# PSUM bank assignment for the first sum-of-squares job of a layer, against the MoE write-back banks of the layer before

A Trainium2 kernel in raw Bass, reviewed for correctness before it was run.

## The reference

~~~python
import jax, jax.numpy as jnp
from jax import lax
import numpy as np
D_MODEL = 1024
BATCH = 1
SEQ = 128
DEPTH = 2
DEC_BATCH = 1
DEC_SEQ = 256
PAST_LEN = 128
GRID_W = 64
D_CONV = 512
CONV_K = 31
N_HEADS = 8
QK_NOPE = 64
QK_ROPE = 32
QK_DIM = QK_NOPE + QK_ROPE
V_DIM = 64
Q_LORA = 256
KV_LORA = 128
N_GROUPS = 4
EXPERTS_PER_GROUP = 4
N_EXPERTS = N_GROUPS * EXPERTS_PER_GROUP
TOP_K_IN_GROUP = 2
D_EXPERT = 256
ROPE_BASE = 10000.0
Q_BLOCK = 128
EPS = 1e-6
IN_W = 2 * D_CONV + Q_LORA + KV_LORA + QK_ROPE + 2 * D_MODEL
kernel_name = 'hybrid_conv_mla_hmoe_diffusion_step'
def rms_norm(x, g):
    xf = x.astype(jnp.float32)
    y = xf * lax.rsqrt(jnp.mean(xf * xf, axis=-1, keepdims=True) + EPS)
    return (y * g.astype(jnp.float32)).astype(x.dtype)
def layer_norm(x, g, b):
    xf = x.astype(jnp.float32)
    mu = jnp.mean(xf, axis=-1, keepdims=True)
    var = jnp.mean(jnp.square(xf - mu), axis=-1, keepdims=True)
    y = (xf - mu) * lax.rsqrt(var + EPS)
    return (y * g.astype(jnp.float32) + b.astype(jnp.float32)).astype(x.dtype)
def axial_rope(x, rows, cols):
    half = QK_ROPE // 2
    nf = half // 2
    freqs = ROPE_BASE ** (-jnp.arange(nf, dtype=jnp.float32) / nf)
    def rot(xa, pos):
        ang = pos.astype(jnp.float32)[:, None] * freqs
        cos = jnp.cos(ang)[:, None, :]
        sin = jnp.sin(ang)[:, None, :]
        xf = xa.astype(jnp.float32)
        x1, x2 = xf[..., :nf], xf[..., nf:]
        return jnp.concatenate([x1 * cos - x2 * sin, x2 * cos + x1 * sin], axis=-1)
    out = jnp.concatenate([rot(x[..., :half], rows), rot(x[..., half:], cols)], axis=-1)
    return out.astype(x.dtype)
def rope_heads(x, rows, cols):
    return jnp.concatenate([x[..., :QK_NOPE], axial_rope(x[..., QK_NOPE:], rows, cols)], axis=-1)
def adaln(c_vec, w_ada, b_ada):
    mod = jax.nn.silu(c_vec) @ w_ada + b_ada
    return jnp.split(mod[:, None, :], 6, axis=-1)
def split_projection(proj):
    i0 = 2 * D_CONV
    i1 = i0 + Q_LORA
    i2 = i1 + KV_LORA
    i3 = i2 + QK_ROPE
    return proj[..., :i0], proj[..., i0:i1], proj[..., i1:i2], proj[..., i2:i3], proj[..., i3:]
def conv_module(conv_in, w_dw, b_dw, ln_g, ln_b, w_pw2):
    a, b = jnp.split(conv_in, 2, axis=-1)
    u = a * jax.nn.sigmoid(b)
    u = lax.conv_general_dilated(
        u, w_dw[:, None, :], window_strides=(1,), padding=[(CONV_K // 2, CONV_K // 2)],
        dimension_numbers=('NWC', 'WIO', 'NWC'), feature_group_count=D_CONV) + b_dw
    u = jax.nn.silu(layer_norm(u, ln_g, ln_b))
    return u @ w_pw2
def mla_queries(q_lat, q_lora_g, w_uq, q_norm_g):
    cq = rms_norm(q_lat, q_lora_g)
    q = (cq @ w_uq).reshape(cq.shape[0], cq.shape[1], N_HEADS, QK_DIM)
    return rms_norm(q, q_norm_g)
def mla_keys_values(ckv, krope, w_ukv, k_norm_g):
    bsz, length = ckv.shape[0], ckv.shape[1]
    kv = (ckv @ w_ukv).reshape(bsz, length, N_HEADS, QK_NOPE + V_DIM)
    k_nope, v = kv[..., :QK_NOPE], kv[..., QK_NOPE:]
    k_pe = jnp.broadcast_to(krope[:, :, None, :], (bsz, length, N_HEADS, QK_ROPE))
    k = rms_norm(jnp.concatenate([k_nope, k_pe], axis=-1), k_norm_g)
    return k, v
def attend(q, k, v):
    bsz, s = q.shape[0], q.shape[1]
    nb = s // Q_BLOCK
    qb = q.reshape(bsz, nb, Q_BLOCK, N_HEADS, QK_DIM).transpose(1, 0, 2, 3, 4)
    scale = QK_DIM ** -0.5
    def block(qi):
        sc = jnp.einsum('bqhd,bkhd->bhqk', qi, k).astype(jnp.float32) * scale
        p = jax.nn.softmax(sc, axis=-1).astype(v.dtype)
        return jnp.einsum('bhqk,bkhv->bqhv', p, v)
    o = lax.map(block, qb)
    return o.transpose(1, 0, 2, 3, 4).reshape(bsz, s, N_HEADS * V_DIM)
def hier_moe(h, w_group, b_group, w_expert, b_expert, w1, w3, w2):
    bsz, s, d = h.shape
    t = h.reshape(-1, d)
    g_logits = (t @ w_group + b_group).astype(jnp.float32)
    g_prob = jax.nn.softmax(g_logits, axis=-1)
    g_idx = jnp.argmax(g_logits, axis=-1)
    g_w = jnp.take_along_axis(g_prob, g_idx[:, None], axis=-1)
    e_logits = (t @ w_expert + b_expert).astype(jnp.float32).reshape(-1, N_GROUPS, EXPERTS_PER_GROUP)
    e_sel = jnp.take_along_axis(e_logits, g_idx[:, None, None], axis=1)[:, 0]
    e_prob = jax.nn.softmax(e_sel, axis=-1)
    top_v, top_i = lax.top_k(e_prob, TOP_K_IN_GROUP)
    top_v = top_v / jnp.sum(top_v, axis=-1, keepdims=True)
    ids = g_idx[:, None] * EXPERTS_PER_GROUP + top_i
    comb = jnp.sum(jax.nn.one_hot(ids, N_EXPERTS, dtype=jnp.float32) * (g_w * top_v)[..., None], axis=1)
    hid = jax.nn.silu(jnp.einsum('td,edf->tef', t, w1)) * jnp.einsum('td,edf->tef', t, w3)
    hid = hid * comb.astype(hid.dtype)[..., None]
    y = jnp.einsum('tef,efd->td', hid, w2)
    return y.reshape(bsz, s, d)
def trunk_layer(x, c_vec, lp, ctx_cache, pos):
    shift1, scale1, gate1, shift2, scale2, gate2 = adaln(c_vec, lp['w_ada'], lp['b_ada'])
    h = rms_norm(x, lp['norm1']) * (1 + scale1) + shift1
    conv_in, q_lat, kv_lat, k_rope, gates = split_projection(h @ lp['w_in'])
    conv_out = conv_module(conv_in, lp['conv_dw'], lp['conv_dw_b'], lp['conv_ln_g'], lp['conv_ln_b'], lp['w_pw2'])
    q = mla_queries(q_lat, lp['q_lora_norm'], lp['w_uq'], lp['q_norm'])
    ckv = rms_norm(kv_lat, lp['kv_lora_norm'])
    k, v = mla_keys_values(ckv, k_rope, lp['w_ukv'], lp['k_norm'])
    if ctx_cache is not None:
        rows, cols = pos
        q = rope_heads(q, rows, cols)
        k = rope_heads(k, rows, cols)
        k_ctx, v_ctx = mla_keys_values(ctx_cache[0], ctx_cache[1], lp['w_ukv'], lp['k_norm'])
        k = jnp.concatenate([k, k_ctx], axis=1)
        v = jnp.concatenate([v, v_ctx], axis=1)
    att = attend(q, k, v) @ lp['w_o']
    g_conv, g_att = jnp.split(jax.nn.sigmoid(gates), 2, axis=-1)
    x = x + gate1 * ((g_conv * conv_out + g_att * att) @ lp['w_out'])
    h2 = rms_norm(x, lp['norm2']) * (1 + scale2) + shift2
    x = x + gate2 * hier_moe(h2, lp['w_group'], lp['b_group'], lp['w_expert'], lp['b_expert'],
                             lp['w1'], lp['w3'], lp['w2'])
    return x, ckv, k_rope
def setup_inputs(seed: int = 0) -> dict:
    key = jax.random.key(seed)
    ks = jax.random.split(key, 32)
    def nrm(k, shape, scale=1.0):
        return jax.random.normal(k, shape, dtype=jnp.float32) * scale
    L = DEPTH
    return {
        'x_prompt': nrm(ks[0], (BATCH, SEQ, D_MODEL)),
        'x_sample': nrm(ks[1], (DEC_BATCH, DEC_SEQ, D_MODEL)),
        'cache_ckv': nrm(ks[2], (DEC_BATCH, DEPTH, PAST_LEN, KV_LORA)),
        'cache_krope': nrm(ks[3], (DEC_BATCH, DEPTH, PAST_LEN, QK_ROPE)),
        'c': nrm(ks[4], (DEC_BATCH, D_MODEL)),
        'c_ctx': nrm(ks[5], (D_MODEL,)),
        'w_ada': nrm(ks[6], (L, D_MODEL, 6 * D_MODEL), 0.5 * D_MODEL ** -0.5),
        'b_ada': nrm(ks[7], (L, 6 * D_MODEL), 0.01),
        'norm1': 1.0 + nrm(ks[8], (L, D_MODEL), 0.01),
        'w_in': nrm(ks[9], (L, D_MODEL, IN_W), D_MODEL ** -0.5),
        'q_lora_norm': 1.0 + nrm(ks[10], (L, Q_LORA), 0.01),
        'w_uq': nrm(ks[11], (L, Q_LORA, N_HEADS * QK_DIM), Q_LORA ** -0.5),
        'kv_lora_norm': 1.0 + nrm(ks[12], (L, KV_LORA), 0.01),
        'w_ukv': nrm(ks[13], (L, KV_LORA, N_HEADS * (QK_NOPE + V_DIM)), KV_LORA ** -0.5),
        'q_norm': 1.0 + nrm(ks[14], (L, QK_DIM), 0.01),
        'k_norm': 1.0 + nrm(ks[15], (L, QK_DIM), 0.01),
        'w_o': nrm(ks[16], (L, N_HEADS * V_DIM, D_MODEL), (N_HEADS * V_DIM) ** -0.5),
        'conv_dw': nrm(ks[17], (L, CONV_K, D_CONV), CONV_K ** -0.5),
        'conv_dw_b': nrm(ks[18], (L, D_CONV), 0.01),
        'conv_ln_g': 1.0 + nrm(ks[19], (L, D_CONV), 0.01),
        'conv_ln_b': nrm(ks[20], (L, D_CONV), 0.01),
        'w_pw2': nrm(ks[21], (L, D_CONV, D_MODEL), D_CONV ** -0.5),
        'w_out': nrm(ks[22], (L, D_MODEL, D_MODEL), D_MODEL ** -0.5),
        'norm2': 1.0 + nrm(ks[23], (L, D_MODEL), 0.01),
        'w_group': nrm(ks[24], (L, D_MODEL, N_GROUPS), D_MODEL ** -0.5),
        'b_group': nrm(ks[25], (L, N_GROUPS), 0.01),
        'w_expert': nrm(ks[26], (L, D_MODEL, N_EXPERTS), D_MODEL ** -0.5),
        'b_expert': nrm(ks[27], (L, N_EXPERTS), 0.01),
        'w1': nrm(ks[28], (L, N_EXPERTS, D_MODEL, D_EXPERT), D_MODEL ** -0.5),
        'w3': nrm(ks[29], (L, N_EXPERTS, D_MODEL, D_EXPERT), D_MODEL ** -0.5),
        'w2': nrm(ks[30], (L, N_EXPERTS, D_EXPERT, D_MODEL), D_EXPERT ** -0.5),
    }
def reference(x_prompt, x_sample, cache_ckv, cache_krope, c, c_ctx, w_ada, b_ada, norm1, w_in,
              q_lora_norm, w_uq, kv_lora_norm, w_ukv, q_norm, k_norm, w_o, conv_dw, conv_dw_b,
              conv_ln_g, conv_ln_b, w_pw2, w_out, norm2, w_group, b_group, w_expert, b_expert,
              w1, w3, w2):
    n_lat = x_sample.shape[1]
    n_rows = n_lat // GRID_W
    rows = jnp.repeat(jnp.arange(n_rows, dtype=jnp.int32), GRID_W)
    cols = jnp.tile(jnp.arange(GRID_W, dtype=jnp.int32), n_rows)
    c_ctx_vec = c_ctx[None, :]
    xp, xs = x_prompt, x_sample
    ckv_list, krope_list = [], []
    for l in range(DEPTH):
        lp = {
            'w_ada': w_ada[l], 'b_ada': b_ada[l], 'norm1': norm1[l], 'w_in': w_in[l],
            'q_lora_norm': q_lora_norm[l], 'w_uq': w_uq[l], 'kv_lora_norm': kv_lora_norm[l],
            'w_ukv': w_ukv[l], 'q_norm': q_norm[l], 'k_norm': k_norm[l], 'w_o': w_o[l],
            'conv_dw': conv_dw[l], 'conv_dw_b': conv_dw_b[l], 'conv_ln_g': conv_ln_g[l],
            'conv_ln_b': conv_ln_b[l], 'w_pw2': w_pw2[l], 'w_out': w_out[l], 'norm2': norm2[l],
            'w_group': w_group[l], 'b_group': b_group[l], 'w_expert': w_expert[l],
            'b_expert': b_expert[l], 'w1': w1[l], 'w3': w3[l], 'w2': w2[l],
        }
        xp, ckv_l, krope_l = trunk_layer(xp, c_ctx_vec, lp, None, None)
        ckv_list.append(ckv_l)
        krope_list.append(krope_l)
        xs, _, _ = trunk_layer(xs, c, lp, (cache_ckv[:, l], cache_krope[:, l]), (rows, cols))
    new_ckv = jnp.stack(ckv_list, axis=1)
    new_krope = jnp.stack(krope_list, axis=1)
    return (xp, xs, new_ckv, new_krope)
_drawn_inputs = setup_inputs
def setup_inputs(seed=0):
    import zlib
    import numpy as np
    out = dict(_drawn_inputs(seed))
    spreads = {}
    factors = {'cache_ckv': 4.982,
     'cache_krope': 8.0,
     'b_ada': 4.073,
     'norm1': 5.854,
     'q_lora_norm': 8.0,
     'kv_lora_norm': 5.912,
     'q_norm': 8.0,
     'k_norm': 8.0,
     'conv_dw_b': 8.0,
     'conv_ln_g': 8.0,
     'conv_ln_b': 8.0,
     'norm2': 5.724,
     'b_group': 8.0,
     'b_expert': 6.672}
    for name, (base, spread) in spreads.items():
        noise = np.random.default_rng([zlib.crc32(name.encode()), seed]).standard_normal(out[name].shape)
        drawn = base * np.exp(spread * noise) if base else spread * noise
        out[name] = __import__('jax').numpy.asarray(drawn.astype(out[name].dtype))
    for name, factor in factors.items():
        out[name] = (out[name] * factor).astype(out[name].dtype)
    return out
~~~

## The kernel before

This version failed with a data race:

~~~text
PsumBankConflict: PSUM bank conflict (core 0): DVE READ(ps) and the earlier PE WRITE(ps) both use PSUM bank 0, partitions 0-31, and nothing orders them: the earlier instruction is PE instruction #2531 and engine DVE is only synchronized with PE instructions through #2518. Two engines may not access one 2048-byte PSUM bank within the same 32-partition quadrant at the same time, reads included and whether or not their bytes overlap (here partitions 0-127 on PE and 0-127 on DVE): the bank is one single-ported RAM per partition and the hardware does not arbitrate. On trn2 the NEFF runs to completion and NRT reports TRAINIUM_NC_ERROR_TYPE_PSUM_COLLISION (NRT_EXEC_COMPLETED_WITH_ERR, code 1004), a colliding read can return corrupted data and a colliding Activation or DVE write is mostly dropped; measured for every pairing of a PE write, an Activation read or write and a DVE read or write in one block, clean across quadrants and across banks. Order the two with a semaphore wait, or put them on different banks. (neuron-cc's scheduler fences such pairs, in a pass concourse does not run; Tile serializes the accesses to each PSUM bank.)
Prior Instruction I-4470 :  PE Matmult wait:S[sq_ready]>=17 out=[dt.float32@ps_set:[[4096, 128], [1, 384]]] in=[dt.float32@gates_73_set:[[6144, 128], [1, 384]], dt.float32@const_52_set+128:[[628, 128], [1, 128]]] start_tensor_calc=True stop_tensor_calc=False tile_size=(128, 128) tile_position=(0, 0) 
[cut]
~~~

Parts that the change does not touch are left out, as marked.

~~~python
from contextlib import ExitStack
import numpy as np
import concourse.bass as bass
from concourse import mybir
F32 = mybir.dt.float32
I32 = mybir.dt.int32
F32R = mybir.dt.float32r
ALU = mybir.AluOpType
ACT = mybir.ActivationFunctionType
AX_X = mybir.AxisListType.X
P = 128
LAYERS = 2
D = 1024
KD = D // P
CTX, LAT, PAST = 128, 256, 128
TOK = CTX + LAT
TT = TOK // P
KEYS = TOK + PAST
KT = KEYS // P
GRID_W = 64
DC = 512
KC = DC // P
TAPS = 31
HALF = TAPS // 2
H, NOPE, ROPE, VD = 8, 64, 32, 64
QK = NOPE + ROPE
NF = ROPE // 4
QL, KVL = 256, 128
LAT_W = QL + KVL + ROPE
SMALL = 296
GROUPS, EPG = 4, 4
EXPERTS = GROUPS * EPG
FE = 256
EPS = 1e-6
U_CTX = HALF
U_LAT = HALF + CTX + HALF
U_W = U_LAT + LAT + HALF
Z_W = U_W - 2 * HALF
Z_LAT = CTX + HALF
UNIT = 2048
SLOTS = 6
ADA_UNITS = 6 * D * KD // UNIT
ADA_FIRST = 2 * D * KD // UNIT
ADA_COLS = UNIT // KD
FIRST_STEPS = ADA_FIRST // 2
GATE_ADAS = [(1, 2, 2, 2, 2, 2, 1, 1), (1,) * KD]
ADA_AHEAD = 5
LAT_ADA = 3
SQUARES_ALONE = KD - 2
ADA_BANK = 7
COND_AT = 32 - 2
NEXT_WOUT = (1, 1, 2, 0)
def pre_stream(l):
    ada = iter([("ada", n) for n in range(ADA_FIRST, ADA_UNITS)])
    if l == 0:
        out = []
        for b in range(FIRST_STEPS):
            out += [("first", b), ("first", FIRST_STEPS + b)]
            if b < 2:
                out.append(("lat", b))
        out.append(("glu", 0))
        for c in range(1, KC):
            out += [("glu", c), next(ada)]
        out += [("uq", 0), ("ukv", 0)]
    else:
        out = [("lat", 0)] + [next(ada) for _ in range(ADA_AHEAD)] + [("lat", 1), next(ada)]
        out += [("glu", 0), ("glu", 1), ("glu", 2), next(ada), ("glu", 3), next(ada)]
        out += [("uq", 0), ("ukv", 0)]
    for c in range(KD):
        out += [("gate", c)] + [next(ada) for _ in range(GATE_ADAS[l][c])]
    nxt = iter(range(ADA_FIRST))
    for name in ("wo", "pw2"):
        for c in range(2):
            out += [(name, c), ("next", next(nxt))]
    for c in range(4):
        out.append(("wout", c))
        out += [("next", next(nxt)) for _ in range(NEXT_WOUT[c])]
    assert not list(nxt)
    return out
PRE = [[e for e in pre_stream(l) if l < LAYERS - 1 or e[0] != "next"] for l in range(LAYERS)]
PRE_AT = [{e: n for n, e in enumerate(units)} for units in PRE]
PRE_UNITS = [len(units) for units in PRE]
PRE_BASE = [sum(PRE_UNITS[:l]) for l in range(LAYERS + 1)]
PAIR = 2
PAIRS = GROUPS // PAIR
PAIR_EXPERTS = PAIR * EPG
PAIR_UNITS = 3 * PAIR_EXPERTS
SPLIT = [e for e in PRE[0] if e[0] in ("lat", "glu", "gate", "wo", "pw2", "wout")]
SPLIT_AT = {e: n for n, e in enumerate(SPLIT)}
PRE_SPLITS = len(SPLIT)
EARLY_SPLITS = SPLIT_AT[("wo", 0)]
MOE_PLACES = 4
def place_of(n):
    if SPLIT_AT[("gate", 0)] <= n < EARLY_SPLITS:
        return (n - SPLIT_AT[("gate", 0)]) % 2
    return (n - EARLY_SPLITS + 2) % 3 if n >= EARLY_SPLITS else n % 3
def pair_stream():
    out = [("up", 0, 0), ("up", 0, 1)]
    for e in range(PAIR_EXPERTS - 1):
        out += [("up", e + 1, 0), ("up", e + 1, 1), ("down", e, 0)]
    return out + [("down", PAIR_EXPERTS - 1, 0)]
STREAM = pair_stream()
STREAM_AT = {e: n for n, e in enumerate(STREAM)}
_FIELDS = [("b_ada", 48), ("norm1", KD), ("norm2", KD), ("dw", KC * TAPS), ("dw_b", KC), ("ln_g", KC),
           ("ln_b", KC), ("q_lora", QL // P), ("kv_lora", 1), ("q_norm", QK), ("k_norm", QK),
           ("route_b", GROUPS + EXPERTS), ("route_w", KD * (GROUPS + EXPERTS)),
           ("cache_ckv", PAST), ("cache_kr", ROPE)]
FIELD = {}
NPAR = 0
for _n, _w in _FIELDS:
    FIELD[_n] = (NPAR, NPAR + _w)
    NPAR += _w
NR = GROUPS + EXPERTS
C_ID, C_ONE, C_TRI, C_SLOT, C_FOLD, C_ROPE, C_ORD, C_ADA = 0, 128, 256, 384, 512, 544, 544 + 64, 544 + 68
NCONST = C_ADA + 16
CONV_DIAG = 2 * KD - 3
CONV_PARTS = KD
QUAD = 32
QUADS = P // QUAD
CONV_GLU = [0, 8, 8, 10]
CONV_GATES = [12, 6, 6, 6, 6, 6, 6, 9]
BACK_BANKS = (2, 3, 6, 7, 0, 1, 4, 5)
BACK_EARLY = 3
QUARTERS = 4
def pair_steps(last):
    out = [("split", 3), ("split", 4), ("gate", 0), ("split", 5), ("turn", 0), ("split", 6)]
    for e in range(1, PAIR_EXPERTS - 1):
        out += [("gate", e), ("split", 3 * e + 4)]
        if e == EPG:
            out += [("sum", 0), ("sum", 1)]
        out += [("split", 3 * e + 5), ("turn", e)]
        if e == 2:
            out.append(("places", 0))
        out.append(("split", 3 * e + 6))
    out += [("gate", PAIR_EXPERTS - 1), ("split", PAIR_UNITS + 1), ("turn", PAIR_EXPERTS - 1)]
    out += [("gather", 0), ("gather", 1), ("split", PAIR_UNITS + 2), ("sum", 2), ("sum", 3), ("gather", 2),
            ("gather", 3), ("weights", 0)]
    return [(kind, n) for kind, n in out
            if not last or kind not in ("gather", "weights") and not (kind == "split" and n >= PAIR_UNITS)]
def adas_after(l, kind, c):
    n = PRE_AT[l][(kind, c)] + 1
    out = []
    while n < PRE_UNITS[l] and PRE[l][n][0] in ("ada", "next"):
        out.append(PRE[l][n])
        n += 1
    return out
LATT_AFTER = 2
HROW_EARLY = 5
SHIFT_ROWS = 32
SCORES = H * TT
TURN_LAG = 4
WEIGH_LAG = 6
STEPS = SCORES + WEIGH_LAG
PROBS = 7
TURNED = 4
SCORE_BANKS = (0, 1, 2)
TURN_BANKS = (3, 4, ADA_BANK)
WO_AHEAD = {SCORES: 0, SCORES + 2: 1, SCORES + 4: 2, STEPS - 1: 3}
def score_of(i):
    p, t, a = i // (2 * TT), i % (2 * TT) // 2, i % 2
    return 2 * p + a, t
def attention_steps():
    out = []
    for i in range(STEPS):
        if i < SCORES:
            out.append(("scores", i))
        if 0 <= i - TURN_LAG < SCORES:
            out.append(("turn", i - TURN_LAG))
        n = i - WEIGH_LAG
        if n >= 0 and n % 2:
            out.append(("weigh", n // 2))
        if i in WO_AHEAD:
            out.append(("wo", WO_AHEAD[i]))
    return out
def pre_jobs():
    jobs = []
    def add(name, index, taker, bank=None):
        if bank is None:
            bank = add.next
            add.next = (add.next + 1) % add.banks
        jobs.append((name, index, bank, taker))
    add.next, add.banks = 0, ADA_BANK
    add("ss", 0, "act")
    for t in range(TT):
        add("lat", t, "dve", 4 + t)
    for c in range(KC):
        add("glu_a", c, "dve")
        add("glu_b", c, "act")
        if c == LATT_AFTER:
            for n in range(3):
                add("latT", n, "dve")
    for j in range(QUADS):
        add("cpart", j, "act")
    for j in range(2 * TT):
        add("q", j, "act")
    for t in range(KT):
        add("k", t, "act")
        add("v", t, "act")
    add("csum", 0, "act")
    for c in range(KD):
        add("gate", 2 * c, "act")
        add("gate", 2 * c + 1, "act")
    add("mean", 0, "dve")
    for h in range(H):
        add("qT", h, "act")
    add("var", 0, "act")
    for h in range(H):
        add("kT", h, "act")
    for kind, n in attention_steps():
        if kind == "scores":
            add("s", n, "act", SCORE_BANKS[n % 3])
        elif kind == "turn":
            add("pT", n, "act" if n % 2 else "dve", TURN_BANKS[n % 3])
        elif kind == "weigh" and n % TT == TT - 1:
            add("oT", n // TT, "dve", 5 + n // TT % 2)
    add.next, add.banks = 0, ADA_BANK
    for c in range(KD):
        add("wo", c, "dve")
    add("srow", 0, "act")
    for c in range(KD):
        add("pw2", c, "dve")
    for c in range(KD):
        add("wout", c, "dve", c % 2)
        if 2 <= c < HROW_EARLY + 2:
            add("hrow", c - 2, "dve", 5 + c % 2)
    add("lrow", 0, "act", 2)
    add("ss", 1, "act", 3)
    add("lg", 0, "dve", 4)
    for c in range(HROW_EARLY, KD):
        add("hrow", c, "dve", 5 + c % 2 if c < KD - 1 else 0)
    add("rank", 0, "dve", 3)
    return jobs
JOBS = pre_jobs()
JOB = {(n, i): k for k, (n, i, _, _) in enumerate(JOBS)}
FULL_JOBS = [j for j in JOBS if j[0] != "o"]
FULL = {(n, i): k for k, (n, i, _, _) in enumerate(FULL_JOBS)}
TAKEN = {}
for _who in ("act", "dve"):
    for _k, (_n, _i, _, _) in enumerate([j for j in JOBS if j[3] == _who]):
        TAKEN[(_n, _i)] = (_who, _k)
ADA_PARTS = {"ada": (ADA_FIRST, ADA_UNITS), "next": (0, ADA_FIRST)}
def batches_before(l, kind):
    return FIRST_STEPS + 2 * l + (0 if kind == "ada" else 1)
N_TAKEN = {who: sum(j[3] == who for j in JOBS) for who in ("act", "dve")}
def build(nc, wpre, wmoe, x0, cond, par_in, const_in, x_out, ckv_out, kr_out):
    ctx = ExitStack()
    with ctx:
        def sem(name):
            return ctx.enter_context(nc.semaphore(name))
        def up32(n):
            return (n + 31) // 32 * 32
        where = [up32(nc.sbuf_base)]
        names = set()
        def place(name, n, dt=F32, at=None):
            assert name not in names
            names.add(name)
            if at is None:
                at = region(n)
            return nc.alloc_sbuf_tensor_at(name, [P, n], dt, offset=at)[:, :]
        def region(n):
            at = where[0]
            where[0] = up32(at + 4 * n)
            return at
        def v3(a, c):
            return a.rearrange("p (c n) -> p c n", c=c)
        ring = place("ring", SLOTS * UNIT)
        x = v3(place("x", KD * TOK), KD)
        par = place("par", NPAR)
        const = place("const", NCONST)
        cond_sb = v3(place("cond_sb", KD * 2), KD)
        condp = v3(place("condp", KD * (2 * COND_AT + 2)), KD)
        ada_rows_at = region(ADA_COLS)
        ada_rows = place("ada_rows", ADA_COLS, at=ada_rows_at)
        places_sum = place("places_sum", PAIR * P, F32R, at=ada_rows_at)
        assert PAIR * P <= ADA_COLS
        mod = v3(place("mod", 48 * 2), 48)
        amp = place("amp", 2 * KD * 2).rearrange("p (w c s) -> p w c s", w=2, c=KD)
        rs_at = region(Z_W)
        rs = place("rs", Z_W, at=rs_at)
        rms_flat = place("rms_rows", TT * P, F32R, at=rs_at)
        rms_rows = v3(rms_flat, TT)
        exo = v3(place("exo", TT * 5, at=rs_at + 4 * TT * P), TT)
        assert TT * P + TT * 5 <= Z_W
        kr_at = region(KT * ROPE)
        kr = v3(place("kr", KT * ROPE, at=kr_at), KT)
        route_rows = place("route_rows", KT * ROPE, at=kr_at)
        small = place("small", SMALL)
        eps = place("eps", 2)
        counts = place("counts", LAYERS, I32)
        rounds = counts[0:1, 0:LAYERS]
        h_hi_at = region(KD * TOK)
        h_hi = v3(place("h_hi", KD * TOK, F32R, at=h_hi_at), KD)
        probsT = v3(place("probsT", TURNED * TOK, at=h_hi_at + 4 * (KD - TURNED) * TOK), TURNED)
        h_lo = v3(place("h_lo", KD * TOK, F32R), KD)
        XW = TOK + 2
        gates_at = region(2 * KD * TOK + 2 * KD)
        xa = v3(place("xa", KD * XW, at=gates_at + 4 * KD * TOK), KD)
        lrow = place("lrow", XW, at=gates_at)
        counting = place("counting", 2 * P, F32R, at=gates_at + 4 * 2 * TOK)
        gates = v3(place("gates", 2 * KD * TOK, at=gates_at), 2 * KD)
        h = gates[:, 0:KD, :]
        conv_diag = v3(place("conv_diag", TAPS * QUAD, at=gates_at + 4 * CONV_DIAG * TOK), TAPS)
        conv_parts = v3(place("conv_parts", QUADS * Z_W, at=gates_at + 4 * CONV_PARTS * TOK), QUADS)
        assert CONV_PARTS * TOK + QUADS * Z_W <= CONV_DIAG * TOK and TAPS * QUAD <= 3 * TOK
        conv_at = region(KC * (U_W + Z_W) + 16)
        hrow_lo = v3(place("hrow_lo", TT * D, F32R, at=conv_at), TT)
        srow = v3(place("srow", 2 * P, F32R, at=conv_at + 4 * TT * D), 2)
        assert TT * D + 2 * P <= KC * (U_W + Z_W) + 16
        u = v3(place("u", KC * U_W, at=conv_at), KC)
        z = v3(place("z", KC * Z_W, at=up32(conv_at + 4 * KC * U_W)), KC)
        cT_hi = v3(place("cT_hi", KC * TOK, F32R, at=conv_at), KC)
        v_at = region(KT * H * VD)
        v = v3(place("v", KT * H * VD, at=v_at), KT)
        q_at = region(TT * H * QK)
        q = place("q", TT * H * QK, at=q_at).rearrange("p (t h d) -> p t h d", t=TT, h=H)
        k_at = region(KT * H * QK)
        k = place("k", KT * H * QK, at=k_at).rearrange("p (t h d) -> p t h d", t=KT, h=H)
        o_at = q_at + 4 * UNIT
        assert o_at + 4 * UNIT <= k_at + 4 * KT * H * QK
        places_at = region(4 * UNIT)
        qT = v3(place("qT", H * TOK, at=places_at), H)
        kT = v3(place("kT", H * KEYS, at=places_at + 4 * H * TOK), H)
        w_hi = [place(f"w_hi{n}", UNIT, F32R, at=places_at + 4 * 2 * UNIT * n) for n in range(2)]
        w_lo = [place(f"w_lo{n}", UNIT, F32R, at=places_at + 4 * (2 * n + 1) * UNIT) for n in range(2)]
        w_hi.append(place("w_hi2", UNIT, F32R, at=o_at))
        w_lo.append(place("w_lo2", UNIT, F32R, at=q_at))
        w_hi.append(place("w_hi3", UNIT, F32R, at=v_at))
        w_lo.append(place("w_lo3", UNIT, F32R, at=h_hi_at + 4 * KD * TOK))
        work_at = region(3 * TOK + 2 * TOK + KEYS + 1024)
        hrow_hi = v3(place("hrow_hi", TT * D, F32R, at=work_at), TT)
        shift_flat = place("shift_parts", KD * SHIFT_ROWS, F32R, at=work_at + 4 * TT * D)
        shift_parts = shift_flat.rearrange("p (b j n) -> p j b n", b=2, j=KD // 2)
        cT_lo = v3(place("cT_lo", KC * TOK, F32R, at=work_at), KC)
        cq = v3(place("cq", TT * QL, at=work_at), TT)
        ckv = v3(place("ckv", TT * KVL, at=work_at + 4 * TT * QL), TT)
        probsT_at = work_at + 4 * 3 * TOK
        cqT = v3(place("cqT", 2 * TOK, at=probsT_at), 2)
        ckvT_at = probsT_at + 4 * 2 * TOK
        ckvT = place("ckvT", KEYS, at=ckvT_at)
        scratch_at = ckvT_at + 4 * KEYS
        scratch = v3(place("scratch", 1024, at=scratch_at), 2)
        probs = [place(f"probs{n}", TOK, at=work_at + 4 * n * TOK if n < 5 else scratch_at + 4 * (n - 5) * TOK)
                 for n in range(PROBS)]
        sig = v3(place("sig", 2 * TOK, at=scratch_at), 2)
        oT_hi, oT_lo = h_hi[:, 0:4, :], h_lo[:, 0:4, :]
        hg_hi = v3(place("hg_hi", KD * PAIR * P, F32R, at=gates_at), KD)
        hg_lo = v3(place("hg_lo", KD * PAIR * P, F32R, at=gates_at + 4 * KD * PAIR * P), KD)
        assert 2 * KD * PAIR * P <= KD * TOK + UNIT
        hs = v3(place("hs", 2 * FE, at=gates_at + 4 * (KD * TOK + UNIT)), 2)
        hm = v3(place("hm", 2 * FE, at=gates_at + 4 * (KD * TOK + UNIT + 2 * FE)), 2)
        moe_at = h_hi_at
        y_hi = [place("y_hi0", D, F32R, at=gates_at + 4 * 2 * KD * PAIR * P), place("y_hi1", D, F32R, at=moe_at)]
        y_lo = [place("y_lo0", D, F32R, at=q_at + 4 * 2 * UNIT), place("y_lo1", D, F32R, at=moe_at + 4 * D)]
        assert 2 * KD * PAIR * P + D <= KD * TOK + UNIT and 2 * UNIT + D + FE <= (TT + KT) * H * QK
        hT_hi = place("hT_hi", 2 * FE, F32R, at=moe_at + 4 * 2 * D).rearrange("p (s c n) -> p s c n", s=2, c=2)
        hT_lo = [v3(place("hT_lo0", FE, F32R, at=q_at + 4 * (2 * UNIT + D)), 2),
                 v3(place("hT_lo1", FE, F32R, at=moe_at + 4 * (KD * TOK + UNIT + TT * PAIR * P)), 2)]
        pickT = [place("pickT0", TOK, F32R, at=moe_at + 4 * (2 * D + 2 * FE)),
                 place("pickT1", TOK, F32R, at=work_at + 4 * TT * D)]
        assert 2 * D + 2 * FE + TOK <= KD * TOK and TT * D + TOK <= 3 * TOK + 2 * TOK + KEYS + 1024
        pick = v3(place("pick", TT * PAIR * P, F32R, at=moe_at + 4 * (KD * TOK + UNIT)), TT)
        assert UNIT + TT * PAIR * P + FE <= KD * TOK
        unused = place("unused", TT * LAT_W + ROPE, at=q_at + 4 * 2 * UNIT)
        assert 2 * UNIT + TT * LAT_W + ROPE <= (TT + KT) * H * QK
        assert where[0] <= nc.sbuf_usable_end
        at = [0]
        def sm(n):
            at[0] += n
            return small[:, at[0] - n:at[0]]
        lat_ss = sm(6)
        kr_ss = sm(KT)
        lat_r = sm(6)
        head_r = sm(56)
        row_max = head_r[:, 0:H * TT]
        row_sum = head_r[:, H * TT:2 * H * TT]
        head_ss = sm(TT * NR)
        lg = v3(head_ss, TT)
        best = sm(TT)
        tie = v3(sm(TT * 4), TT)
        low = sm(TT)
        oh_r = v3(place("oh_r", (TT + 1) * 4, F32R), TT + 1)
        oh_g = oh_r[:, 0:TT, :].bitcast(F32)
        oh_1 = v3(sm(TT * 4), TT)
# ... lines 384 to 409 left out
        ps = ctx.enter_context(nc.psum_tensor("ps", [P, 8, 512], F32))
# ... lines 411 to 625 left out
        def _(pe):
# ... lines 627 to 655 left out
            def ada_rows_of(w, u, units):
                w = v3(w, KD)
                at = COND_AT - 2 * u
                for c in range(2):
                    for j in range(4):
                        m = mm(ps[32 * j:32 * j + 32, ADA_BANK, 0:ADA_COLS], condp[:, 2 * j + c, at:at + 32], w[:, 2 * j + c, :],
                               start=(u == 0 and c == 0), stop=(u == units - 1 and c == 1))
                        if c == 0 and j == 0:
                            first(m)
                return m
            def ada_columns(batches):
                pe.wait_ge(ada_taken, batches)
                for c in range(2):
                    m = mm(ps[:, ADA_BANK, c * 32:(c + 1) * 32], ada_rows[:, c * P:(c + 1) * P], fold, start=True, stop=True)
                    if c == 0:
                        first(m)
# ... lines 672 to 675 left out
            for l in range(LAYERS):
# ... lines 677 to 705 left out
                def ada(entry):
# ... lines 707 to 709 left out
                    if n == first_unit:
                        pe.wait_ge(adaT_taken, batches_before(l, kind))
                        if kind == "next":
                            wait_taken(pe, l, "pT", max(i for i in range(SCORES) if TURN_BANKS[i % 3] == ADA_BANK))
                        else:
                            pe.wait_ge(x_moe, done * KD + (BACK_BANKS.index(ADA_BANK) + 1))
                    m = ada_rows_of(w, n - first_unit, end - first_unit)
                    if n == end - 1:
                        m.then_inc(ada_full, 1)
                    held.append(raw_used)
                def square_sum():
                    out = begin("ss", 0)
                    for c in range(SQUARES_ALONE):
                        pe.wait_ge(sq_ready, l * 2 * KD + (c + 1))
# ... lines 724 to 837 left out
                def turn_probs(i):
                    hd, t = score_of(i)
                    out = begin("pT", i)
                    if TURN_BANKS[i % 3] == ADA_BANK and i < 3:
                        pe.wait_ge(adaT_taken, batches_before(l, "ada") + 1)
                    pe.wait_ge(probs_scaled, l * SCORES + (i + 1))
# ... lines 844 to 906 left out
                def behind_wout(c):
# ... lines 908 to 913 left out
                    if c == 6:
# ... lines 915 to 917 left out
                        if l < LAYERS - 1:
                            ada_columns(batches_before(l, "next") + 1)
                tokens = pairs(h_hi, h_lo, KD, 0, TOK)
                for c in range(KD):
# ... lines 922 to 933 left out
                logit_tile(6, 0, True).then_inc(psum_full, 1)
                out = begin("ss", 1)
                pe.wait_ge(sums_ready, l + 1)
                for t in range(TT):
# ... lines 938 to 970 left out
                if l < LAYERS - 1:
                    pe.wait_ge(adaT_taken, batches_before(l, "next") + 1)
                settle(pe)
                def gather_weights(i):
# ... lines 975 to 1003 left out
                def pair_round(i, leads, last):
# ... lines 1005 to 1007 left out
                    def up(e, half):
# ... lines 1009 to 1013 left out
                        if half == 0:
                            if e < 2:
                                pe.wait_ge(x_moe, i * KD + (BACK_BANKS.index(2 + e) + 1))
                            else:
                                pe.wait_ge(hm_ready, ex0 + (e - 1))
# ... lines 1019 to 1049 left out
                    def back(c, b):
                        if b == 1 and c in (0, KD // 2):
                            pe.wait_ge(y_dve, i * (2 * PAIR) + (2 + c // (KD // 2) + 1))
                        out = ps[:, BACK_BANKS[c], 0:TOK]
                        first(mm(out, y_hi[b][:, c * P:(c + 1) * P], pickT[b], start=(b == 0), stop=False))
                        m = mm(out, y_lo[b][:, c * P:(c + 1) * P], pickT[b], start=False, stop=(b == PAIR - 1))
# ... lines 1056 to 1087 left out
                    for c in range(BACK_EARLY, KD):
                        bank = BACK_BANKS[c]
                        if not last and bank in (7, 4, 5):
                            if bank == 7:
# ... lines 1092 to 1109 left out
        def _(act):
# ... lines 1111 to 1124 left out
            for l in range(LAYERS):
# ... lines 1126 to 1130 left out
                def norm():
                    if l > 0:
                        hi(0)
                    for c in range(KD):
                        act.wait_ge(x_moe, done * KD + (c + 1))
                        af(h[:, c, :], x[:, c, :], ACT.Square).then_inc(sq_ready, 1)
                    wait_full(act, l, "ss", 0)
                    af(rs[:, 0:TOK], ps_of("ss", 0)[:, 0:TOK], ACT.Sqrt, bias=eps[:, 0:1],
                       scale=1.0 / D).then_inc(taken["act"], 1)
                    hi(1 if l > 0 else 0)
# ... lines 1141 to 1277 left out
                af(lrow, ps_of("lrow")[:, 0:XW], ACT.Copy).then_inc(taken["act"], 1)
                wait_full(act, l, "ss", 1)
                af(rms, ps_of("ss", 1)[:, 0:TT], ACT.Sqrt, bias=eps[:, 0:1], scale=1.0 / D).then_inc(taken["act"], 1)
                for c in range(HROW_EARLY, KD):
                    rows_top(c)
# ... lines 1283 to 1349 left out
        def _(dve):
# ... lines 1351 to 1375 left out
            def ada_copy(batches):
                dve.wait_ge(ada_full, batches)
                copy(ada_rows, ps[:, ADA_BANK, 0:ADA_COLS]).then_inc(ada_taken, 1)
            def ada_finish(batches, out, bias, units):
                dve.wait_ge(adaT_full, batches)
                src = ps[:, ADA_BANK, 0:64].rearrange("p (c u s) -> p c u s", c=2, s=2)[:, :, 0:units, :]
                vt(out.rearrange("p (u c) s -> p c u s", c=2), src,
                   bias.rearrange("p (u c) -> p c u", c=2).unsqueeze(3).broadcast_to([P, 2, units, 2]), ALU.add
                   ).then_inc(adaT_taken, 1)
            def first_finish(b):
                dve.wait_ge(adaT_full, b + 1)
                src = ps[:, ADA_BANK, 0:64].rearrange("p (c u s) -> p c u s", c=2, s=2)[:, :, 0:2, :]
                out = mod[:, 0:2 * ADA_FIRST, :].rearrange("p (k b c) s -> p b c k s", k=2, c=2)[:, b]
                bias = const[:, C_ADA:C_ADA + 2 * ADA_FIRST].rearrange("p (k b c) -> p b c k", k=2, c=2)[:, b]
# ... lines 1390 to 1393 left out
            for l in range(LAYERS):
# ... lines 1395 to 1421 left out
                def norm(below):
                    wait_taken(dve, l, "ss", 0)
                    chain(nc.vector.reciprocal(rs[:, 0:TOK], rs[:, 0:TOK]))
                    for c in range(KD):
# ... lines 1426 to 1634 left out
                for c in range(KD):
# ... lines 1636 to 1638 left out
                    if c % 4 == 3:
                        lo(next(splits))
                def finish_sum(c):
                    dve.wait_ge(sum_hi_done, l * KD + (c + 1))
                    lower(h_lo[:, c, :], gates[:, c, :], h_hi[:, c, :]).then_inc(merged, 1)
                for c in range(KD):
# ... lines 1645 to 1650 left out
                    if c % 4 == 3:
                        if c == KD - 1:
                            finish_sum(c)
                        lo(next(splits))
                def rows_rest(c):
                    dve.wait_ge(hrow_hi_done, l * KD + (c + 1))
# ... lines 1657 to 1660 left out
                for c in range(KD):
                    if l < LAYERS - 1 and c == KD - 2:
                        ada_copy(batches_before(l, "next") + 1)
                    if l < LAYERS - 1 and c == KD - 1:
                        ada_finish(batches_before(l, "next") + 1, mod[:, 0:2 * ADA_FIRST, :],
                                   pf("b_ada")[:, 2 * (ADA_UNITS - ADA_FIRST):2 * ADA_UNITS], ADA_FIRST)
                    if 3 <= c < HROW_EARLY + 3:
# ... lines 1668 to 1679 left out
                    if c % 2:
                        for n in splits:
                            lo(n)
                            break
                wait_taken(dve, l, "ss", 1)
                mark(nc.vector.reciprocal(inv, rms))
                mark(nc.vector.reciprocal(cwr[:, :, EPG], rms))
# ... lines 1687 to 1773 left out
                def pair_round(i, pair, last):
# ... lines 1775 to 1798 left out
                    for kind, n in pair_steps(last):
# ... lines 1800 to 1803 left out
                        else:
                            {"split": lo, "places": places, "gate": gated, "turn": hT, "sum": total}[kind](n)
                    for c, bank in enumerate(BACK_BANKS):
                        dve.wait_ge(back_full, i * KD + (c + 1))
                        for st, (a, b) in enumerate(((0, CTX), (CTX, TOK))):
# ... lines 1809 to 1838 left out
def _pre_units(w, l):
# ... lines 1840 to 1845 left out
    by = {"lat": np.concatenate([_unit(latent[:, n]) for n in range(2)]), "glu": _fold(glu, 256),
          "gate": _fold(w_in[:, i3:], 256), "uq": _unit(_fold(w["w_uq"][l], H * QK)[0]), "ukv": _unit(ukv),
          "pw2": _fold(w["w_pw2"][l], 512), "wo": _fold(w["w_o"][l], 512), "wout": _fold(w["w_out"][l], 256),
          "ada": _fold(w["w_ada"][l], ADA_COLS), "first": _fold(w["w_ada"][l], ADA_COLS), "next": _fold(w["w_ada"][(l + 1) % LAYERS], ADA_COLS)}
    return np.stack([by[kind][n] for kind, n in PRE[l]])
def _moe_units(w, l):
# ... lines 1852 to 1887 left out
def kernel(**inputs):
# ... lines 1889 to 1901 left out
    args = [nc.dram_tensor(n, a.shape, F32, kind="ExternalInput").ap() for n, a in arrays.items()]
    outs = [("x_out", (P, KD, TOK)), ("ckv_out", (LAYERS, P, CTX)), ("kr_out", (LAYERS, CTX, ROPE))]
    args += [nc.dram_tensor(n, s, F32, kind="ExternalOutput").ap() for n, s in outs]
# ... lines 1905 to 1909 left out
~~~

## The change

At the start of a layer the squares are summed on PE while DVE is still adding the last MoE write-back tiles into `x`. The change puts that sum in `BACK_BANKS[0]`, the write-back bank that DVE drains first, so the first square being ready already means the bank is free. The round-robin counter starts at 1, so every later job keeps the bank it had. PE keeps summing the first six squares one column block at a time as DVE finishes those blocks of `x`.

~~~diff
--- before.py
+++ after.py
@@ -178,10 +178,10 @@
         if bank is None:
             bank = add.next
             add.next = (add.next + 1) % add.banks
         jobs.append((name, index, bank, taker))
-    add.next, add.banks = 0, ADA_BANK
-    add("ss", 0, "act")
+    add.next, add.banks = 1, ADA_BANK
+    add("ss", 0, "act", BACK_BANKS[0])
     for t in range(TT):
         add("lat", t, "dve", 4 + t)
     for c in range(KC):
         add("glu_a", c, "dve")
~~~

## The check

The check is the build for the chip, then a run in the instruction-level simulator with its race detector on. The run must end, and the outputs must be finite and agree with the reference within bounds. The ways it can end:

A. it passes
B. a data race: two accesses to the same memory (SBUF, PSUM or DRAM) that nothing orders, a PSUM bank conflict among them
C. a semaphore race: a wait that different increments can meet, or an increment or clear that is not ordered with a wait and can change what the wait sees
D. deadlock or hang: instructions wait on each other for ever, whether the build finds the cycle, the simulator stops, or the run times out
E. NaN or inf turns up in an output or on the way
F. wrong values: finite, but they differ from the reference by more than the check allows
G. a read of memory that was never written or still holds another tile's data, or an access out of bounds
H. the build refuses the kernel: no space, an operand or instruction that the hardware rules do not allow, or a check of the builder such as low-precision accumulation
I. the chip stops the program with an error

## The review, before the run

**The old failure, in numbers.** The PE write waits `sq_ready>=17`, which is `l * 2 * KD + (c + 1)` with l=1, c=0. `sq_ready` comes from ACT after `act.wait_ge(x_moe, done * KD + (c + 1))`. So PE knew only that DVE had finished write-back c=0, which is bank 2. It wrote bank 0, which is c=4 in `BACK_BANKS = (2, 3, 6, 7, 0, 1, 4, 5)`.

**New order on bank 2.** DVE reads bank 2 for c=0 and raises `x_moe`. ACT waits for that count, squares block 0 and raises `sq_ready` to 17. PE waits for 17 and writes bank 2. The chain is closed, provided the `x_moe` increment sits on the second of the two stream instructions for c; that line is not shown. PE's own write-back and `up` matmuls in bank 2 come earlier in its program. While the sum stays open, DVE reads only banks 3, 6, 7, 0, 1, 4, 5.

**x_moe base.** Layer 0 waits for `0 * KD + 1`, so eight counts must be there from the start. After r rounds, the last round's c=0 raises the count to 8r+1. This matches `done * KD + 1` with done=r, and the `i * KD + ...` wait in `up`.

**Other banks early in layer 1.**
- Bank 7: `ada` waits for `x_moe` at `BACK_BANKS.index(ADA_BANK) + 1` = 4, the count for c=3. Safe.
- Banks 4, 5, 6 (`lat`): these matmuls need the normalised `h_hi`/`h_lo`. DVE makes the normalised rows behind them after `wait_taken(dve, l, "ss", 0)`, hence after all eight squares and all eight write-back reads.
- Bank 0: its first user is now `latT 0`. The job list no longer has an in-layer predecessor there, but PE has passed the eighth square by then, so the c=4 read is ordered. `lat 0` and `glu_a 0` were already first users of their banks, so `begin` must handle that case.

**Round-robin.** Formerly `ss` took 0 and left `add.next` at 1. Now `ss` has an explicit bank and the counter starts at 1. The sequence is unchanged: `glu_a 0` in 1, `glu_b 0` in 2, then 3, 4, 5, 6, `latT` in 0, 1, 2, and so on.

**New reuse of bank 2.** `glu_b 0` now follows `ss 0` in this bank. `begin` is not shown, but job banks are set explicitly in many places, so it must look up the predecessor by bank and wait for ACT's `taken`. ACT takes `ss 0` in `norm()`, before any glu input exists, so this adds no cycle. The glu data depends on `rs` in any case.

**Counts.** Job order, takers, `JOB`, `FULL` and `TAKEN` indices are unchanged, so `psum_full` and `taken` waits keep their values. `ps_of("ss", 0)` takes its bank from the same table, so ACT reads where PE writes.

**SBUF overlap.** Squares go to `h` at floats 0 to 3071 of the gates area. `y_hi[0]` starts at 4096, so late `back` matmuls do not read overwritten data. `hg_hi`/`hg_lo` do overlap `h`, but the `up` matmuls finish before `back_full`.

**Build and numerics.** `BACK_BANKS` is defined before `pre_jobs()` runs. The output is 384 fp32 columns, within one 512-column bank. The PSUM page of the Trainium skill describes `first_mm` as clearing bits over one bank's written quadrants; no other group is open in bank 2 then. Arithmetic is untouched.

**Least trust.** The layer 0 to layer 1 handover deserves the least trust. The earlier run stopped there, so later layer 1 accesses were never checked by the detector. The last two squares (`SQUARES_ALONE = KD - 2`) are partly hidden. Nothing visible breaks the chain.

Chances: A 0.79, B 0.09, C 0.02, D 0.03, E 0.01, F 0.04, G 0.01, H 0.01, I 0.00.

Forecast: A

## The result

The version passed the check. It also gave the right result on a Trainium2 chip.

## Why

**What the earlier run settles.** In the version before, the flagged PE write waits `S[sq_ready]>=17` and writes bank 0. PE asks for `l * 2 * KD + (c + 1)`, which is 17 at l=1, c=0. ACT raises that count after `act.wait_ge(x_moe, done * KD + (c + 1))` with c=0.

So count 17 proves one thing about the write-back: DVE has finished its first tile, in `BACK_BANKS[0]`, bank 2. Bank 0 is fifth in `BACK_BANKS = (2, 3, 6, 7, 0, 1, 4, 5)`. The detector reported that nothing ordered the DVE read with that write. The report's DVE instruction is cut off, so its identity as the read for c=4 is inferred from this order.

**Why bank 2 holds.** DVE reads bank 2 for c=0 and raises `x_moe`. ACT waits for it and raises `sq_ready`. PE waits for that and writes bank 2. The wait PE already had now covers the bank it writes. The diff itself adds no semaphore, count or instruction; what `begin` emits for the moved job is not shown. DVE's remaining seven tiles are in other banks.

The same pattern stood elsewhere in the kernel. For its first two experts `up` waits for `i * KD + (BACK_BANKS.index(2 + e) + 1)`, the count for bank `2 + e`, and the `ada` rows use bank 7 after `BACK_BANKS.index(ADA_BANK) + 1`. The sum of squares was the user whose wait and bank did not match.

**Why bank 0 is safe without `ss`.** Its first job in a layer is now `latT 0`. PE comes to it after at least `SQUARES_ALONE` = 6 waits on `sq_ready`, up to 22 in layer 1. Those imply `x_moe` through c=5, which includes c=4 for bank 0.

**Why nothing else moved.** `ss 0` used to take bank 0 and leave `add.next` at 1. It now has an explicit bank and the counter starts at `add.next, add.banks = 1, ADA_BANK`. `glu_a 0` still gets bank 1 and `glu_b 0` bank 2. Job order and takers are unchanged, so the numbers in `FULL` and `TAKEN` are unchanged.

Within a layer, the one new pair of neighbouring jobs in a bank is `glu_b 0` after `ss 0` in bank 2. Its data depends on the normalised rows, which DVE makes after `wait_taken(dve, l, "ss", 0)`, when ACT has already read the sum.

**Slips to avoid (not run).** `BACK_BANKS[1]` would put the sum in bank 3, while count 17 proves only bank 2 drained: the same conflict again. Keeping bank 0 and using other columns would not help either, since the report says the conflict holds "whether or not their bytes overlap". Leaving the counter at 0 would shift the banks of the `glu` and `latT` jobs and many after them. Whether that alone would fail is not settled.

**What is not settled.** The bodies of `begin` and the write-back add are left out. The claim that `x_moe` rises on the last read of each tile rests on the pass, not on a printed line.

## On a chip

A simulator pass shows that the detector found no unordered pair in the modelled run; it does not itself show how the silicon behaves, and the PSUM page of the Trainium skill says the hardware does not arbitrate a bank collision, so a missed one could return wrong data. Here a Trainium2 run also gave the right result, which supports the ordering, though nothing shown says how many runs were made.

## The review in hindsight

The review was right. The deciding step was "PE knew only that DVE had finished write-back c=0, which is bank 2", turned round to show that bank 2 is the one bank count 17 covers. Following the freed bank 0 to `latT 0`, and checking that the counter starting at 1 keeps every later bank, closed two of the ways in which a moved job could have done harm; the review also checked `glu_b 0`, the next user of bank 2.

One step could have been argued from less. For bank 0 it says "PE has passed the eighth square by then", which is sound, since the sum that the later jobs depend on takes all eight blocks. The printed loop over `SQUARES_ALONE` covers six squares and the remaining two are in left-out lines. Six already imply the c=4 read, given the proviso on `x_moe`, so the conclusion does not need the last two. The proviso on the `x_moe` increment was stated openly, and the pass agrees with it.

## What to carry to other kernels

When an accumulator overlaps another engine's drain of several PSUM banks, work out which banks its first wait proves drained, and check that the accumulator's bank is among them and that no other accumulation group is open there. A count that proves one tile drained says nothing of the banks of tiles drained after it. When a job leaves a round-robin for a fixed bank, recompute the sequence for the jobs after it, and check both the next user of the bank it left and the next user of the bank it joined.
